# A change to a kernel

A Trainium2 kernel in raw Bass. Each change is traced through the code before it is run; then its result is given, and at the end why.

## The inputs

From the reference program:

~~~python
D_MODEL = 2048
BATCH = 1
SEQ = 256
DEPTH = 1
D_MIX = D_MODEL
D_POOL = D_MIX // 2
POOL_WINDOWS = (2, 4, 8, 16)
N_POOL_GROUPS = len(POOL_WINDOWS)
POOL_GROUP = D_POOL // N_POOL_GROUPS
D_ATTN = D_MIX - D_POOL
HEAD_DIM = 128
N_HEADS = D_ATTN // HEAD_DIM
IDX_HEADS = 16
IDX_DIM = 64
TOPK_MAX = 256
Q_BLOCK = 128
D_FF = 5632
CONV_WIDTH = 3
EPS = 1e-6
D_IN = D_POOL + 3 * D_ATTN + IDX_HEADS * IDX_DIM + IDX_DIM + IDX_HEADS
DEPTH_2 = 2
N_MIXERS = 2
N_FOX_LAYERS = (DEPTH_2 + 1) // 2
N_RET_LAYERS = DEPTH_2 // 2
FOX_HEAD_DIM = 128
FOX_HEADS = D_MODEL // FOX_HEAD_DIM
FOX_WIDTH = FOX_HEADS * FOX_HEAD_DIM
FOX_BLOCK = 128
FOX_IN_COLS = 4 * FOX_WIDTH + FOX_HEADS
RET_QK_DIM = 256
RET_HEADS = D_MODEL // RET_QK_DIM
RET_V_DIM = 2 * RET_QK_DIM
RET_QK_WIDTH = RET_HEADS * RET_QK_DIM
RET_V_WIDTH = RET_HEADS * RET_V_DIM
RET_CHUNK = 128
RET_IN_COLS = 2 * RET_QK_WIDTH + 2 * RET_V_WIDTH
ROPE_BASE = 10000.0
LN_EPS = 1e-5
GN_EPS = 1e-6
QK_EPS = 1e-6
def setup_inputs(seed=0):
    out = dict(first_inputs(seed))
    for name, value in second_inputs(seed + 1).items():
        if name != "x":
            out[name + "_2"] = value
    return out
def setup_inputs(seed=0):
    import zlib
    import numpy as np
    out = dict(_drawn_inputs(seed))
    spreads = {}
    factors = {'pool_scale': 4.675,
     'q_norm_g': 8.0,
     'k_norm_g': 8.0,
     'ffn_norm_g': 4.061,
     'conv_b': 8.0,
     'fox_b_f_2': 3.858,
     'fox_q_gain_2': 8.0,
     'fox_k_gain_2': 8.0}
    for name, (base, spread) in spreads.items():
        noise = np.random.default_rng([zlib.crc32(name.encode()), seed]).standard_normal(out[name].shape)
        drawn = base * np.exp(spread * noise) if base else spread * noise
        out[name] = jnp.asarray(drawn.astype(out[name].dtype))
    for name, factor in factors.items():
        out[name] = (out[name] * factor).astype(out[name].dtype)
    return out
~~~

## The kernel

This version passes the check below. Parts that the changes do not touch are left out, as marked.

~~~python
import numpy as np
import concourse.bass as bass
from concourse import mybir
from contextlib import ExitStack
F32 = mybir.dt.float32
F32R = mybir.dt.float32r
ALU = mybir.AluOpType
ACT = mybir.ActivationFunctionType
AX = mybir.AxisListType.X
P = 128
S = 256
TOK = S // P
# ... lines 13 to 85 left out
    def at(self, k=0, times=1):
        v = (self.base + k) * times
        return v if self.i is None else self.i * (self.per * times) + v
# ... lines 89 to 94 left out
def constants():
# ... lines 96 to 99 left out
    first = np.ones((len(POOL_W), POOL_HEAD), np.float32)
# ... lines 101 to 110 left out
    return {
# ... lines 112 to 115 left out
        "decay": np.ascontiguousarray(dec.reshape(P, -1), dtype=np.float32),
    }
def mixers_kernel(nc, x, x_cols, w_in_narrow, fox_w_forget, w_in, pool_w, w_out, w_up, w_down, fox_w_in, fox_b_f, fox_w_out,
# ... lines 119 to 121 left out
    with ctx:
        def sb(name, shape, dt=F32):
            return ctx.enter_context(nc.sbuf_tensor(name, shape, dt))
        def sem(name):
            return ctx.enter_context(nc.semaphore(name))
# ... lines 127 to 137 left out
        qk_at = nc.sbuf_base
# ... lines 139 to 142 left out
        s_sb = sb("s_sb", [P, 3 * P])
# ... lines 144 to 167 left out
        tq = heads[:].rearrange("p (b c) -> p b c", b=2)
        c_nat = sb("c_nat", [P, TOK * FOX_HEADS])
        cT = qT[0:FOX_HEADS, 1, :]
        stats = sb("stats", [P, TOK, 4, 6])
        mv = sb("mv", [P, TOK, 2])
        row_sums = sb("row_sums", [P, TOK, NOUT])
        row_stat = sb("row_stat", [P, TOK, 4])
        ln_sums, ln_squares = sb("ln_sums", [P, TOK, NOUT]), sb("ln_squares", [P, TOK, NOUT])
        ln_stat = sb("ln_stat", [P, 4, TOK])
        spare = z[:, 4:6, :, :].rearrange("p b t c -> p (b t c)")
        pool_in = z[:, 2:6, :, :].rearrange("p b t c -> p (b t c)")[:, 0:8 * (S + 2)].rearrange("p (f s) -> p f s", f=8)
        sum_odd = tmp[:, 0:4 * (S + 8)].rearrange("p (f s) -> p f s", f=4)
        sum_even = qk[:].rearrange("p t h c -> p (t h c)")[:, 0:4 * (S + 4)].rearrange("p (f s) -> p f s", f=4)
        gate_cols = z[:, 3, :, :].rearrange("p t c -> p (t c)").rearrange("p (f s) -> p f s", f=GROUP)
        kwT, wT, diag, rbc = (spare[:, (2 + k) * S:(3 + k) * S] for k in range(4))
        fT = spare[0:FOX_HEADS, 0:5 * S].rearrange("p (a s) -> p a s", a=5)
        table = sb("table", [P, RET_HEADS * 3 * P])
        rel = table[:, 12 * P:18 * P].rearrange("p (b c) -> p b c", b=2)
        isc = table[:, 18 * P:21 * P]
        kiT = table[:, 21 * P:23 * P]
        arena_at = nc.sbuf_base
        arena = sb("arena", [P, 6144 + KT])
        def part(at, *shape):
            n = int(np.prod(shape))
            names = "abc"[:len(shape)]
            kw = dict(zip(names, shape))
            return arena[:, at:at + n].rearrange(f"p ({' '.join(names)}) -> p {' '.join(names)}", **kw)
        qiT, poolT, pw = part(0, 8, S), part(2048, 8, S), part(4096 + KT, 8, 256)
        up = [part(a * 4 * (S + 2), 4, S + 2) for a in range(2)]
        conv = [part(2064 + a * 4 * S, 4, S) for a in range(2)]
        th = part(4112, 4, S)
        gbc = part(0, 2, D)
        att_gain, xT = arena[:, 0:KT], part(KT, KT, S)
        decay_rows = arena[:, 0:FOX_HEADS * S]
        c_dram = nc.dram_tensor("forget_sums", [FOX_HEADS, S], F32)
        rp = arena[:, 4096:6144]
        up_turned = z[:, 2:4, :, :].rearrange("p a t (f b c) -> p a t f b c", f=4, b=P // QUAD)
        qkT = qk[:].rearrange("p t h c -> p (t h c)").rearrange("p (g s) -> p g s", g=8)
        def squares_of(buffer):
            return buffer.rearrange("p (t g b c) -> p t g b c", t=TOK, g=8, b=P // QUAD)
        fox_turned, ret_turned = squares_of(spare), squares_of(rp)
        gate_turned = z[:, 4, :, :].rearrange("p t (f b c) -> p t f b c", f=GROUP, b=P // QUAD)
        y_turned = z[:, 4:6, :, :].rearrange("p h t (k b c) -> p h t k b c", k=4, b=P // QUAD)
        y_cols = heads[:].rearrange("p (k s) -> p k s", k=4)
        def square(squares, k, g0, n):
            b, a = k % 4, k // 4
            out = qkT[QUAD * b:QUAD * (b + 1), g0:g0 + n, :].rearrange("p g (t a c) -> p t a g c", t=TOK, a=4)[:, :, a]
            return out, squares[QUAD * a:QUAD * (a + 1), :, g0:g0 + n, b, :]
        def rounded(name, at, *shape):
            return nc.alloc_sbuf_tensor_at(name, [P, *shape], F32R, offset=at)
# ... lines 218 to 224 stand in the diff
        M = [mix_banks[:, b, :] for b in range(4)]
        G_FFN, G_POOL, G_Q, G_K, G_FQ, G_FK, G_LG, G_LB = 0, 16, 24, 25, 26, 27, 28, 44
        G_FOX4 = 60
        VECTORS = 68
        raw_full = [sem(f"raw_full{k}") for k in range(RAW)]
        hi_done, lo_done = sem("hi_done"), sem("lo_done")
        used = sem("used")
        drained = [sem("drained0"), sem("drained1")]
        x_full, c_full = [sem(f"x_full{k}") for k in range(CH)], sem("c_full")
        rows_full = sem("rows_full")
        g_full, v_full, b_full = sem("g_full"), sem("v_full"), sem("b_full")
        first_raw, first_x, first_hi, first_lo = (sem("first_" + n) for n in ("raw", "x", "hi", "lo"))
        second_raw = sem("second_raw")
        xn_ready = sem("xn_ready")
        ssq_done = sem("ssq_done")
        xt_mm, xt_hi, xt_lo = sem("xt_mm"), sem("xt_hi"), sem("xt_lo")
        ones_set, first_row = sem("ones_set"), sem("first_row")
        dve = sem("dve_chain")
        dve_n = [0]
        idx_mm, qi_copied = sem("idx_mm"), sem("qi_copied")
        half_done, half_copied, half_out = sem("half_done"), sem("half_copied"), sem("half_out")
        rel_mm, rel_sb, rel_add = sem("rel_mm"), sem("rel_sb"), sem("rel_add")
        d_full, rbc_mm, rbc_sb, ki_part, ki_full, w_full = (sem(n) for n in (
            "diag_full", "rbc_mm", "rbc_sb", "ki_part", "ki_full", "w_full"))
        xt_aff, ln_centred, ln_scaled = (sem(n) for n in ("xt_aff", "ln_centred", "ln_scaled"))
        ln_shift, ln_row, ln_square = sem("ln_shift"), sem("ln_row"), sem("ln_square")
        ln_first_t, ln_first_hi, ln_first_aff, ln_first_lo = (sem("ln_first_" + n) for n in ("t", "hi", "aff", "lo"))
        f_rows = sem("f_rows")
        c_ready, out_ready = sem("c_ready"), sem("out_ready")
        pooled, py_mm, py_hi, py_lo = (sem(n) for n in ("pooled", "py_mm", "py_hi", "py_lo"))
        out_sem = sem("out_sem")
        row_mm, row_add, row_mean = sem("row_mm"), sem("row_add"), sem("row_mean")
        row_var, row_eps, row_pow, row_centred = (sem("row_" + n) for n in ("var", "eps", "pow", "centred"))
        f_step, f_mm = sem("f_step"), sem("f_mm")
        want, got, added, pc = sem("power_want"), sem("power_got"), sem("power_added"), sem("power_const")
        W_RET = 4 + FOX_GROUPS + 1
        class Att:
            def __init__(self, p):
                self.gated = sem(p + "gated")
                self.tanh = sem(p + "tanh")
                self.masked, self.inverse = sem(p + "masked"), sem(p + "inverse")
                if p == "fox_":
                    self.turned, self.q_moved, self.k_moved = (sem(p + n) for n in ("turned", "q_moved", "k_moved"))
                    self.gate_moved = sem(p + "gate_moved")
                else:
                    self.normed, self.qk_mm, self.qk_sb = (sem(p + n) for n in ("normed", "qk_mm", "qk_sb"))
                self.biased = sem(p + "biased")
                self.s_mm, self.maxed, self.exped = sem(p + "s_mm"), sem(p + "maxed"), sem(p + "exped")
                self.p_mm, self.p_sb = sem(p + "p_mm"), sem(p + "p_sb")
                self.normal, self.y_sb = sem(p + "normal"), sem(p + "y_sb")
                self.y_mm, self.y_hi, self.y_lo = sem(p + "y_mm"), sem(p + "y_hi"), sem(p + "y_lo")
        att, fox = Att("att_"), Att("fox_")
        r_rot, r_gated, r_tanh = sem("r_rot"), sem("r_gated"), sem("r_tanh")
        r_chain, r_rot_chain, fox_norm = sem("r_chain"), sem("r_rot_chain"), sem("fox_norm")
        ln_full = sem("ln_full")
        r_turned, r_qk_act, r_s_mm, r_st, r_o_mm = (sem("r_" + n) for n in ("turned", "qk_act", "s_mm", "st", "o_mm"))
        r_qk_lo = sem("r_qk_lo")
        r_v_lo, r_s_parts = sem("r_v_lo"), sem("r_s_parts")
        r_t, r_y, r_y_mm, r_hi, r_lo = (sem("r_" + n) for n in ("t", "y", "y_mm", "hi", "lo"))
        r_y_turned, r_y_moved = sem("r_y_turned"), sem("r_y_moved")
        u_turned, u_up, u_aff, u_c1, u_conv = ([sem(f"u_{n}{a}") for a in range(2)]
                                               for n in ("turned", "up", "aff", "c1", "conv"))
        u_copied = sem("u_copied")
        u_tanh, u_r, u_act, u_hi, u_lo = (sem("u_" + n) for n in ("tanh", "r", "act", "hi", "lo"))
        def flat(a):
            return a.rearrange("p f s -> p (f s)")
        def tiles(w):
            return w.rearrange("(k p) c -> p k c", p=P)
        w_in_v, w_out_v, w_up_v, w_down_v = tiles(w_in), tiles(w_out), tiles(w_up), tiles(w_down)
        fox_in_v, fox_out_v = fox_w_in.rearrange("j (k p) c -> p (j k) c", p=P), tiles(fox_w_out[0])
        ret_in_v, ret_out_v = tiles(ret_w_in[0]), tiles(ret_w_out[0])
        def block_out(eng, blk):
            eng.wait_ge(drained[blk.base % 2], blk.plus(2).over(2).at())
        def all_out(eng, blk):
            eng.wait_ge(drained[0], blk.plus(1).over(2).at())
            eng.wait_ge(drained[1], blk.over(2).at())
        def parts(g):
            j = g.base - (TOTAL - HELD)
            if g.i is None and 0 <= j < HELD - SPLIT:
                hi, lo, k = (y_hi, y_lo, 4 * j) if j < 2 else (x_hi, x_lo, 4 * j)
                return (a[:, k:k + 4, :].rearrange("p k s -> p (k s)") for a in (hi, lo))
            return w_hi[:, g.base % SPLIT, :], w_lo[:, g.base % SPLIT, :]
        def row_bank(nb):
            return acc[(nb // 2 + RET_B) % 2][nb % 2][:]
        block = ctx.enter_context(nc.Block())
        @block.sync
        def _(sp):
            def chunk(g, src, kk=KC, n=COL):
                if g.base >= RAW or g.i is not None:
                    sp.wait_ge(lo_done, g.at(1 - RAW))
                slot = g.base % RAW
                sp.dma_start(raw[:, slot, 0:kk * n].rearrange("p (k c) -> p k c", k=kk), src)\
                    .then_inc(raw_full[slot], 16)
            def in_block(g, w_v, c0, n=COL, kk=KC, first=0):
                for c in range(first, KT // kk):
                    chunk(g.plus(c), w_v[:, c * kk:(c + 1) * kk, bass.ds(c0, n)], kk, n)
                return g.plus(KT // kk)
            def out_blocks(g, w_v, k0, kt):
                for n in range(NOUT):
                    for c in range(kt // KC):
                        chunk(g.plus(n * (kt // KC) + c),
                              w_v[:, bass.ds(k0 + c * KC, KC), n * COL:(n + 1) * COL])
                return g.plus(NOUT * kt // KC)
            x_v = x[0].rearrange("(t p) d -> p t d", p=P)
            g = Count(0)
            xc_v = x_cols[:, KT:].rearrange("p (k s) -> p k s", k=KT)
            def x_rows(k):
                c = slice(k * COL, (k + 1) * COL)
                sp.dma_start(res[:, :, c], x_v[:, :, c]).then_inc(rows_full, 16)
            for k, s in ((0, first_raw), (1, raw_full[0])):
# ... lines 335 to 410 left out
        def _(pool):
            def load(dst, src, s):
                pool.dma_start(dst, src).then_inc(s, 16)
            def power(k, o, i_, eps, folded=0):
# ... lines 415 to 417 left out
                nc.gpsimd.tensor_tensor(o, i_, pconst[:, c:c + 1].to_broadcast([P, n]), ALU.add).then_inc(added, 1)
# ... lines 419 to 472 left out
            for t in range(TOK):
                pool.wait_ge(row_var, t + 1)
                var = row_stat[:, t, 2:3] if t == 0 else mv[:, 1, 1:2]
                nc.gpsimd.tensor_tensor(row_stat[:, t, 2:3], var, pconst[:, 1:2], ALU.add)\
# ... lines 477 to 481 left out
        def _(pe):
            def mm(o, l, r, start, stop):
                return nc.tensor.matmul(o, l, r, start=start, stop=stop)
            def chunk(g, b, lhs_hi, lhs_lo, k0, first, last, kk=KC, n=COL, banks=None):
                pe.wait_ge(lo_done, g.at(1))
                slot = g.base % SPLIT
                for k in range(kk):
                    wh = w_hi[:, slot, k * n:(k + 1) * n]
                    wl = w_lo[:, slot, k * n:(k + 1) * n]
                    for t in range(TOK):
# ... lines 492 to 494 left out
                        mm(o, xh, wh, first and k == 0, False)
                        mm(o, xh, wl, False, False)
                        done = mm(o, xl, wh, False, last and k == kk - 1)
                done.then_inc(used, 1)
            def high_first(g, b, c):
                pe.wait_ge(lo_done, g.at(1))
                slot = g.base % SPLIT
                def high(k):
                    for t in range(TOK):
                        xh = x_hi[:, KC * c + k, t * P:(t + 1) * P]
                        mm(acc[b][t][:], xh, w_hi[:, slot, k * COL:(k + 1) * COL], c == 0 and k == 0, False)
                        mm(acc[b][t][:], xh, w_lo[:, slot, k * COL:(k + 1) * COL], False, False)
                def low(k):
                    for t in range(TOK):
                        done = mm(acc[b][t][:], x_lo[:, KC * c + k, t * P:(t + 1) * P],
# ... lines 510 to 552 left out
            def xt(phase, j):
# ... lines 554 to 561 left out
                for k in range(2):
                    for t in range(TOK):
                        apart = phase == 3 and j == 0
                        c = t * P if apart else k * S + t * P
                        done = nc.tensor.transpose(M[3 * k if apart else j % 4][:, c:c + P],
                                                   res[:, t, (2 * j + k) * P:(2 * j + k + 1) * P], ident[:])
                    if apart and k == 0:
                        done.then_inc(ln_first_t, 1)
                done.then_inc(xt_mm, 1)
            def warm(n, lhs, rhs):
                for _ in range(n):
                    mm(M[2][:, 0:P], lhs, rhs, True, True)
            def last_rows(g, blk, y0):
# ... lines 575 to 577 left out
                for t in range(TOK):
                    for k in range(KC):
                        wh, wl = w_hi[:, slot, k * COL:(k + 1) * COL], w_lo[:, slot, k * COL:(k + 1) * COL]
                        yh, yl = y_hi[:, y0 + k, t * P:(t + 1) * P], y_lo[:, y0 + k, t * P:(t + 1) * P]
                        mm(acc[par][t][:], yh, wh, k == 0, False)
                        mm(acc[par][t][:], yh, wl, False, False)
                        done = mm(acc[par][t][:], yl, wh, False, k == KC - 1)
# ... lines 585 to 594 left out
            def narrow_block(g, blk, n, kk):
# ... lines 596 to 598 left out
                for c in range(KT // kk):
                    pe.wait_ge(lo_done, g.at(c + 1))
                    slot = (g.base + c) % SPLIT
                    for k in range(kk):
                        wh, wl = w_hi[:, slot, k * n:k * n + P], w_lo[:, slot, k * n:k * n + P]
                        t = c * kk + k
                        mm(o, wh, x_hi[:, t, :], t == 0, False)
                        mm(o, wl, x_hi[:, t, :], False, False)
                        done = mm(o, wh, x_lo[:, t, :], False, t == KT - 1)
                    done.then_inc(used, 1)
            def forget_block(g, blk):
# ... lines 610 to 614 left out
                for k in range(KT):
                    w = w_hi[:, g.base % SPLIT, k * FORGET_PAD:k * FORGET_PAD + n]
                    mm(o, w, x_hi[:, k, :], k == 0, False)
                    done = mm(o, w, x_lo[:, k, :], False, k == KT - 1)
                done.then_inc(used, 1)
            none = lambda s: None
            def att_step(A, what, n, h, group, blk0):
# ... lines 622 to 632 left out
                elif what == "S":
# ... lines 634 to 641 left out
                    for t in range(TOK):
                        o = M[1][:, t * P:(1 + 2 * t) * P]
                        done = mm(o, q[:, t * P:(t + 1) * P], k[:, 0:(t + 1) * P], True, True)
# ... lines 645 to 652 left out
                elif what == "V":
# ... lines 654 to 659 left out
                    mm(M[3][:, 0:S], v[:, 0, :], pT[:, 0:2 * P], True, False)
                    mm(M[3][:, P:S], v[:, 1, :], pT[:, 2 * P:3 * P], False, True).then_inc(A.y_mm, 1)
            ATT_AT = {0: "T", 1: "S", 3: "PT", 4: "V"}
            def att_slots(A, n, group, blk0, stride=STRIDE, late=0):
                def step(s):
                    for h in range(GROUP):
                        if s - late - stride * h in ATT_AT:
                            att_step(A, ATT_AT[s - late - stride * h], n.plus(h), h, group, blk0)
# ... lines 668 to 679 left out
            def columns_block(g, free, banks, step, slot=0, phase=None, halved=False, first=FIRST_HALF):
                def part(c, order):
                    at = (g.base + c) % SPLIT
                    for n, (k, half) in enumerate(order):
# ... lines 684 to 690 left out
                        for f in (2 * half, 2 * half + 1):
                            cols_of = slice(k * COL + f * P, k * COL + (f + 1) * P)
                            o = banks[:, f, :].rearrange("p (a s) -> p a s", a=2)
                            if kt > 0:
                                mm(o[:, 0, :], w_lo[:, at, cols_of], x_hi[:, kt, :], False, False)
                            done = mm(o, w_hi[:, at, cols_of], x_both[:, :, kt, :], kt == 0, kt == KT - 1)
                            if kt == 0:
                                mm(o[:, 0, :], w_lo[:, at, cols_of], x_hi[:, kt, :], False, False)
                    return done
                def long_first(c):
                    at = (g.base + c) % SPLIT
                    def high(k):
                        kt = c * KC + k
                        for f in range(NOUT):
                            w = w_hi[:, at, k * COL + f * P:k * COL + (f + 1) * P]
                            mm(banks[:, f, :].rearrange("p (a s) -> p a s", a=2), w, x_both[:, :, kt, :], kt == 0, False)
                    def low(k):
                        for f in range(NOUT):
                            w = w_lo[:, at, k * COL + f * P:k * COL + (f + 1) * P]
                            done = mm(banks[:, f, 0:S], w, x_hi[:, c * KC + k, :], False, False)
# ... lines 711 to 752 left out
            def spread(s):
                if s == 13:
                    pe.wait_ge(v_full, 16)
                    pe.wait_ge(d_full, 1)
                    mm(acc[1][0][:, 0:S], ones[:], diag, True, True).then_inc(rbc_mm, 1)
# ... lines 758 to 760 left out
            def indexer(s):
# ... lines 762 to 776 left out
                for t in range(TOK):
                    for h in pair:
                        half = slice(IDX_DIM * (h % 2), IDX_DIM * (h % 2 + 1))
                        done = mm(M[h % 2][:, t * P:(1 + 2 * t) * P], qiT[half, h // 2, t * P:(t + 1) * P],
# ... lines 781 to 785 left out
            def pool_step(s):
                t = s - POOL_AT
                if 0 <= t < 8:
# ... lines 789 to 794 left out
                    for k in range(2):
                        done = mm(M[t % 2][:, 0:S], pw[:, 2 * (t // 2) + k, (t % 2) * P:(t % 2 + 1) * P],
# ... lines 797 to 810 left out
            def scales(s):
                if s == 4:
                    pe.wait_ge(d_full, 2)
                    mm(M[3][:, 0:S], ones[:], diag, True, True).then_inc(rbc_mm, 1)
# ... lines 815 to 826 left out
                    ffn_pair(Count(FFN_0 + FFN_IN + (d - 1) * per, per, i), Count(FFN_B + 2 + (d - 1) * 6, 6, i),
                             Count(d, 1, i).at(), d == 1)
            g, blk = Count(FOX_0 - 2 * FFN_OUT - FFN_IN), Count(FOX_B - 14)
            in_block(g, blk, none, 0)
            columns_block(g.plus(8), [[(rbc_sb, 2)], []], mix_banks, none)
            pe.wait_ge(u_lo, PAIRS - 1)
            out_blocks(g.plus(16), blk.plus(2), 4, 4, none, 0)
            pe.wait_ge(u_lo, PAIRS)
            out_blocks(Count(FOX_0 - FFN_OUT), Count(FOX_B - 8), 0, 2, none, 0)
            pe.wait_ge(u_lo, PAIRS + 1)
            last_out(Count(FOX_0 - 4), Count(FOX_B - 4), 2, 2)
            def forget(s):
                if s == 11:
                    pe.wait_ge(c_ready, 1)
                    pe.wait_ge(xt_lo, 24)
                    for t in range(TOK):
                        done = nc.tensor.transpose(M[0][:, t * 16:(t + 1) * 16], cT[:, t * P:(t + 1) * P],
                                                   ident[0:FOX_HEADS, 0:FOX_HEADS])
                    done.then_inc(f_mm, 1)
            in_block(Count(FOX_0), Count(FOX_B), none, 0, build=2)
            forget_block(Count(FOX_0 + 8), Count(FOX_B + 1))
            def gate_block(g, blk, step, slot):
                columns_block(g, [[blk.plus(-2)], [blk.plus(-1)]], acc_banks, step, slot, halved=True, first=blk.base % 2)
            for b in range(1, 3):
                in_block(Count(FOX_0 + 1 + 8 * b), Count(FOX_B + 1 + b), forget, 8 * b)
            in_block(Count(FOX_0 + 25), Count(FOX_B + 4), forget, 24)
            per = FOX_IN + FOX_OUT
            def fox_group(i):
                g = Count(FOX_0 + 1 + FOX_IN - per, per, i)
                blk = Count(FOX_B + 5 - FOX_PER, FOX_PER, i)
                n = Count(-4, 4, i)
                step = att_slots(fox, n, Count(i - 1), blk, STRIDE, HEAD_LATE[i])
                for b in range(3):
                    in_block(g.plus(8 * b), blk.plus(b), step, 8 * b)
                if i < FOX_GROUPS - 1:
                    in_block(g.plus(24), blk.plus(3), step, 24)
                    pe.wait_ge(fox.y_lo, n.at(4))
                    out_blocks(g.plus(32), blk.plus(4), 0, 4, none, 0)
                    return
                gate_block(g.plus(24), blk.plus(3), step, 24)
                pe.wait_ge(fox.y_lo, n.at(4))
                step = att_slots(fox, Count(FOX_HEADS - 4), Count(FOX_GROUPS - 1), blk.plus(5), TAIL_STRIDE)
                att_tail(g.plus(32), blk.plus(5), 0, step, 4, (fox.y_lo, FOX_HEADS), 3)
            for i in range(1, FOX_GROUPS):
                fox_group(i)
            def ret_step(what, n, h, group, blk0, tail):
                if what == "S":
                    if h == 0:
                        all_out(pe, blk0)
# ... lines 876 to 887 stand in the diff
                    pe.wait_ge(r_v_lo, n.at(1))
                    if h > 0:
                        pe.wait_ge(r_t, n.at())
                    for c, bank, t in ((0, 0, 0), (1, 1, 0), (2, 1, 1)):
                        sh, sl = s_hi[:, c * P:(c + 1) * P], s_lo[:, c * P:(c + 1) * P]
                        vh, vl = v_hi[:, h, t, :], v_lo[:, h, t, :]
                        mm(M[bank][:], sh, vh, c < 2, False)
                        mm(M[bank][:], sh, vl, False, False)
                        done = mm(M[bank][:], sl, vh, False, c != 1)
                    done.then_inc(r_o_mm, 1)
                elif what == "Y":
                    pe.wait_ge(r_y, n.at(1))
                    for k in range(4):
                        for t in range(TOK):
                            c = (k % 2) * S + t * P
                            done = nc.tensor.transpose(M[2 + k // 2][:, c:c + P], y_sb[:, t, k * P:(k + 1) * P], ident[:])
                    done.then_inc(r_y_mm, 1)
            def ret_slots(n, group, blk0, tail=False):
                at, stride = ({2: "S", 4: "O", 7: "Y"}, RET_TAIL_STRIDE) if tail else ({2: "S", 4: "O"}, RET_STRIDE)
                def step(s):
                    for h in range(RET_PAIR):
                        if s - stride * h in at:
                            ret_step(at[s - stride * h], n.plus(h), h, group, blk0, tail)
                return step
            warm(WARM_NORM, ident[:], ident[:])
            xt(3, 0)
            xt(3, 1)
            in_block(Count(RET_0), Count(RET_B), none, 0, build=3)
            for b in range(1, 6):
                if b >= 4:
                    pe.wait_ge(r_v_lo, b - 3)
                in_block(Count(RET_0 + 8 * b), Count(RET_B + b), none, 8 * b)
            per = RET_IN + RET_OUT
            def ret_group(i):
                last = i is None
                g = Count(RET_0 + RET_IN - per, per, i) if not last else Count(TOTAL - 2 * RET_OUT - RET_IN)
                blk = Count(RET_B + 6 - 10, 10, i) if not last else Count(RET_B + 10 * RET_GROUPS - 14)
                group = Count(-1, 1, i) if not last else Count(RET_GROUPS - 2)
                n = Count(-2, 2, i) if not last else Count(RET_HEADS - 4)
                step = ret_slots(n, group, blk)
                for b in range(6):
                    if b >= 4:
                        pe.wait_ge(r_v_lo, n.at(b - 1))
                    in_block(g.plus(8 * b), blk.plus(b), step, 8 * b)
                pe.wait_ge(r_lo, n.at(2))
                step = none
                if last:
                    step = ret_slots(Count(RET_HEADS - 2), Count(RET_GROUPS - 1), blk.plus(6), True)
                out_blocks(g.plus(48), blk.plus(6), 0, 8, step, 0)
# ... lines 937 to 946 left out
            def rows_out(t, nb):
# ... lines 948 to 952 left out
                for c in range(2):
# ... lines 954 to 957 left out
                    for k in range(KC):
# ... lines 959 to 961 left out
                        mm(o, xh, wh, kt == 4, False)
                        mm(o, xh, wl, False, False)
                        done = mm(o, xl, wh, False, kt == 7)
# ... lines 965 to 969 left out
        def _(act):
# ... lines 971 to 1059 left out
            def att_step(A, what, n, h, gq, gk):
# ... lines 1061 to 1066 left out
                elif what == "P":
# ... lines 1068 to 1070 left out
                    for t in range(TOK):
                        c = slice(t * P, (1 + 2 * t) * P)
                        done = a_(p_sb[:, c], s_sb[:, c], ACT.Exp, bias=nmax[:, t:t + 1], accum_out=sums[:, t:t + 1])
# ... lines 1074 to 1079 left out
            def att_slots(A, n, gq, gk, y0, gated, stride=STRIDE, late=0):
                def step(s):
                    s = s - late
# ... lines 1083 to 1104 left out
            def ret_move(group):
                def step(s):
# ... lines 1107 to 1113 left out
                    if s == QK_HI_AT:
                        act.wait_ge(r_qk_act, group.at(0, 2) + 1)
                        for g in range(0, 8, 4):
                            done = a_(qk_hi[:, g:g + 4, :], qkT[:, g:g + 4, :], ACT.Copy)
# ... lines 1118 to 1142 left out
            def by_halves(j):
                for k in range(KC):
# ... lines 1145 to 1149 left out
                    c = slice(k * COL, (k + 1) * COL)
# ... lines 1151 to 1481 left out
        def _(v):
# ... lines 1483 to 1508 left out
            def split_part(g, n):
                v.wait_ge(hi_done, g.at(1))
                hi, lo = parts(g)
                c = slice(n * COL, (n + 1) * COL)
# ... lines 1513 to 1515 left out
            def add_out(g, blk, nb, sums_too=False, banks=None):
# ... lines 1517 to 1520 left out
                for t in range(TOK):
                    c = slice(nb * COL, (nb + 1) * COL)
                    if sums_too:
                        done = add_and_sum(t, nb, acc[par][t][:])
                    else:
                        done = V.tensor_tensor(res[:, t, c], acc[par][t] if banks is None else banks[:, 2 * par + t, :],
                                               res[:, t, c], ALU.add)
                done.then_inc(drained[par], 1)
            def add_and_sum(t, nb, o):
                c = slice(nb * COL, (nb + 1) * COL)
                return V.scalar_tensor_tensor(res[:, t, c], o, 1.0, res[:, t, c], ALU.mult, ALU.add,
# ... lines 1532 to 1586 left out
            def ln_moments(k):
                mean, away = mv[:, :, 0:1].rearrange("p t o -> p (t o)"), ln_stat[:, 2, :]
                link(V.tensor_reduce(ln_stat[:, 1, :], ln_sums[:], AX, ALU.add))
                link(V.scalar_tensor_tensor(away, ln_stat[:, 1, :], D ** -1.5, ln_stat[:, 0, :], ALU.mult, ALU.add))
                link(V.scalar_tensor_tensor(away, away, float(D), away, ALU.mult, ALU.mult))
                v.wait_ge(ln_square, 1)
                link(V.tensor_reduce(ln_stat[:, 3, :], ln_squares[:, :, 0:NOUT - 1], AX, ALU.add))
                link(V.scalar_tensor_tensor(away, ln_stat[:, 3, :], LN_EPS, away, ALU.add, ALU.subtract))
                V.tensor_scalar(mean, ln_stat[:, 1, :], 1.0 / D, None, ALU.mult)
                v.wait_ge(ln_square, 2)
                V.tensor_tensor(mv[:, :, 1:2].rearrange("p t o -> p (t o)"),
                                ln_squares[:, :, NOUT - 1:NOUT].rearrange("p t o -> p (t o)"), away, ALU.add)\
                    .then_inc(want, 1)
                v.wait_ge(want, k + 1)
            def norm_qk(A, link, part, zr, k):
                t = part % 2
                q = z[:, 0:2, t, :]
                if part < 2:
# ... lines 1605 to 1608 left out
                    done = V.tensor_reduce(ssq[:, 8 * t:8 * t + 8], sq.rearrange("p (h c) -> p h c", c=HD), AX, ALU.add)
# ... lines 1610 to 1626 left out
            def att_slots(A, n, y0, forget, head0, mask, stride=STRIDE, late=0):
                def one(h, r):
                    m = n.plus(h)
                    if r == 0 and forget:
                        for t in range(TOK):
                            c = slice(t * P, (1 + 2 * t) * P)
# ... lines 1633 to 1635 left out
                    elif r == 1:
# ... lines 1637 to 1641 left out
                        for t in range(TOK):
                            c = slice(t * P, (1 + 2 * t) * P)
                            if forget:
                                sc = c_nat[:, bass.ds(head0 + (t * FOX_HEADS + h), 1)]
                                done = V.scalar_tensor_tensor(s_sb[:, c], M[1][:, c], sc, mask[:, c], ALU.add, ALU.add)
                            else:
                                done = V.scalar_tensor_tensor(s_sb[:, c], M[1][:, c], HD ** -0.5, mask[:, c], ALU.mult, ALU.add)
                        Chain(A.masked, m, 1).link(done)
                        for t in range(TOK):
                            done = V.reduce_max(nmax[:, t:t + 1], s_sb[:, t * P:(1 + 2 * t) * P], AX, negate=True)
                        done.then_inc(A.maxed, 1)
                    elif r == 2:
                        v.wait_ge(A.exped, m.at(1))
                        Chain(A.inverse, m, 1).link(V.reciprocal(rinv[:], sums[:]))
                        for t in range(TOK):
                            c = slice(t * P, (1 + 2 * t) * P)
# ... lines 1658 to 1670 left out
                def step(s, parts=range(6)):
                    s = s - late
# ... lines 1673 to 1723 left out
            def by_halves(j):
                for k in range(KC):
# ... lines 1726 to 1736 left out
                    c = slice(k * COL, (k + 1) * COL)
                    V.tensor_tensor(w_lo[:, j, c], raw[:, j, c], w_hi[:, j, c], ALU.subtract)\
                        .then_inc(lo_done if k else first_lo, 1)
            def qi_sum(b, banks):
                v.wait_ge(qi_copied, b + 1)
                q = qiT[:, 4 * b:4 * b + 4, :]
                V.tensor_tensor(q, banks[:, :, 0:S], q, ALU.add).then_inc(drained[b], 1)
# ... lines 1744 to 1761 left out
            def indexer(s):
# ... lines 1763 to 1778 left out
                for h in INDEX_AT.get(s, ()):
# ... lines 1780 to 1782 left out
                    for t in range(TOK):
                        c = slice(t * P, (1 + 2 * t) * P)
                        done = V.scalar_tensor_tensor(isc[:, c], rel[:, h % 2, c], w_idx[:, t, h:h + 1], isc[:, c],
                                                      ALU.mult, ALU.add)
# ... lines 1787 to 1789 left out
            def pool_sum(b, n):
# ... lines 1791 to 1793 left out
                V.tensor_tensor(u, acc_banks[:, f:f + 2, 0:S], u, ALU.add)\
# ... lines 1795 to 1799 left out
            def topk(s):
                if s == 0:
                    v.wait_ge(rel_add, 16)
                    v.wait_ge(c_full, 16 * 5)
                    link(V.tensor_tensor(isc, isc, causal[:], ALU.add))
                if s < 16 and s % 2 == 0:
                    for t in range(TOK):
                        c = slice(t * P, (1 + 2 * t) * P)
                        done = V.max(top8[:, t, :], isc[:, c])
                    link(done)
                elif s < 16:
                    for t in range(TOK):
                        c = slice(t * P, (1 + 2 * t) * P)
# ... lines 1813 to 1820 left out
            def doubled(out, pad, a, a_pad, step, f=0):
                def at(x, p, back=0):
                    return x[:, f:4, p - back:p - back + S]
                link(V.tensor_tensor(at(out, pad), at(a, a_pad), at(a, a_pad, step), ALU.add))
# ... lines 1825 to 1891 left out
            def columns_out(blk):
                v.wait_ge(u_copied, 1)
                u = up[1][:, :, 2:S + 2]
                V.tensor_tensor(u, mix_banks[:, :, 0:S], u, ALU.add).then_inc(drained[blk.base % 2], 1)
# ... lines 1896 to 1907 left out
            def taps_of(pair, a, half):
                fs = (2 * half, 2 * half + 1)
                v.wait_ge(u_aff[a], pair.at(0, 2) + half + 1)
                for f in fs:
                    done = V.scalar_tensor_tensor(conv[a][:, f, :], up[a][:, f, 1:S + 1], tap(pair, a, f, 1),
                                                  conv[a][:, f, :], ALU.mult, ALU.add)
                done.then_inc(u_c1[a], 1)
                v.wait_ge(u_c1[a], pair.at(0, 2) + half + 1)
                for f in fs:
                    done = V.scalar_tensor_tensor(conv[a][:, f, :], up[a][:, f, 0:S], tap(pair, a, f, 0),
                                                  conv[a][:, f, :], ALU.mult, ALU.add)
                done.then_inc(u_conv[a], 1)
            def gated(pair):
                v.wait_ge(u_tanh, pair.at(1))
                V.scalar_tensor_tensor(flat(th), flat(th), 1.0, flat(conv[0]), ALU.add, ALU.mult).then_inc(u_r, 1)
# ... lines 1923 to 1927 left out
            def low(n, y0, f=0, nf=4):
                v.wait_ge(u_hi, n.at(1))
                at = slice(y0 + f, y0 + f + nf)
# ... lines 1931 to 2027 left out
            V.scalar_tensor_tensor(fT[:, 0, :], acc[par][0][0:FOX_HEADS, 0:S], bfc[:, 0:1], fT[:, 3, :],
                                   ALU.add, ALU.add).then_inc(drained[par], 1)
            block_out(v, Count(FOX_B + 1))
            def forget(s):
                if s == 10:
                    v.wait_ge(f_step, 4)
                    link(V.scalar_tensor_tensor(fT[:, 3, :], fT[:, 0, :], 0.0, fT[:, 2, :], ALU.min, ALU.subtract))
                    V.tensor_tensor_scan(cT, fT[:, 3, :], fT[:, 4, :], 0.0, ALU.add, ALU.add).then_inc(c_ready, 1)
# ... lines 2036 to 2054 left out
            def gate(t_sem, g_sem, zb, n):
                v.wait_ge(t_sem, n)
                t = z[:, zb, :, :].rearrange("p t c -> p (t c)")
                V.scalar_tensor_tensor(t, tmp[:, 0:TOK * COL], 1.0, t, ALU.add, ALU.mult).then_inc(g_sem, 1)
# ... lines 2059 to 2071 left out
            def gate_sum(blk, n):
# ... lines 2073 to 2075 left out
                V.tensor_tensor(half, acc_banks[:, 2 * par:2 * par + 2, 0:S], half, ALU.add).then_inc(drained[par], 1)
# ... lines 2077 to 2114 left out
            V.tensor_scalar(tq[:, 0, S:2 * S], M[3][:, 0:S], column(G_LG, 1), column(G_LB, 1), ALU.mult, ALU.add)\
                .then_inc(ln_first_aff, 1)
            v.wait_ge(ln_first_hi, 1)
            link(V.tensor_scalar(tq[:, 0, 0:S], M[0][:, 0:S], column(G_LG, 0), column(G_LB, 0), ALU.mult, ALU.add))
            V.tensor_tensor(x_lo[:, 0, :], tq[:, 0, 0:S], x_hi[:, 0, :], ALU.subtract).then_inc(ln_first_lo, 1)
            v.wait_ge(xt_hi, 25)
            V.tensor_tensor(x_lo[:, 1, :], tq[:, 0, S:2 * S], x_hi[:, 1, :], ALU.subtract).then_inc(xt_lo, 1)
            normalise(COL, COL)
            xt_out(3, 1)
            split(g, 2)
            xt_out(3, 2)
            normalise(2 * COL, COL)
            def rotate(group, zr):
                ch = Chain(r_rot_chain, group, 7)
                def step(s):
                    if s == QK_LO_AT:
                        v.wait_ge(r_qk_act, group.at(1, 2))
                        for x in range(0, 8, 4):
                            done = V.tensor_tensor(qk_lo[:, x:x + 4, :], qkT[:, x:x + 4, :], qk_hi[:, x:x + 4, :], ALU.subtract)
                        done.then_inc(r_qk_lo, 1)
                    if s in (26, 28):
                        t = (s - 26) // 2
                        V.transpose(ret_turned[:, t].rearrange("p g b c -> p (g b c)"),
                                    qk[:, t, :, :].rearrange("p h c -> p (h c)")).then_inc(r_turned, 1)
                    if s not in (18, 20, 22, 24):
                        return
                    a, t = (s - 18) // 4, (s - 18) // 2 % 2
                    if s == 18:
                        block_out(v, zr)
                    m = rp.rearrange("p (x a h c) -> p x a h c", x=4, a=2, h=2)
                    src = z[:, a, t, :].rearrange("p (h f c) -> p h f c", h=2, f=2)
                    cos = rot[:, 0, t:t + 1, :].to_broadcast([P, 2, P])
                    sin = rot[:, 1, t:t + 1, :].to_broadcast([P, 2, P])
                    V.tensor_tensor(m[:, 0, a], src[:, :, 0, :], cos, ALU.mult)
                    V.tensor_tensor(m[:, 1, a], src[:, :, 1, :], sin, ALU.mult)
                    V.tensor_tensor(m[:, 2, a], src[:, :, 0, :], sin, ALU.mult)
                    ch.link(V.tensor_tensor(m[:, 3, a], src[:, :, 1, :], cos, ALU.mult))
                    dst = qk[:, t, 4 * a:4 * a + 4, :].rearrange("p (h f) c -> p h f c", h=2)
                    V.tensor_tensor(dst[:, :, 0, :], m[:, 0, a], m[:, 1, a], ALU.subtract)
                    done = V.tensor_tensor(dst[:, :, 1, :], m[:, 2, a], m[:, 3, a], ALU.add)
                    if s < 24:
                        ch.link(done)
                    else:
                        done.then_inc(r_rot, 1)
                        v.wait_ge(r_rot, group.at(1))
                return step
            def ret_slots(n, head0, tail=False):
                yh, yl, stride = (x_hi, x_lo, RET_TAIL_STRIDE) if tail else (y_hi, y_lo, RET_STRIDE)
                def step(s):
                    for h in range(RET_PAIR):
                        one(h, s - stride * h)
                def one(h, r):
                    m = n.plus(h)
                    if r == 2:
                        v.wait_ge(r_s_mm, m.at(1))
# ... lines 2170 to 2178 stand in the diff
                        if h > 0:
                            v.wait_ge(r_y, m.at())
                        ch = Chain(r_chain, m, 1)
                        for t in range(TOK):
                            done = V.bn_stats(stats[:, t, 0, :], M[t][:])
                        ch.link(done)
                        V.memset(small[:, 3:4], 0.0)
                        for t in range(TOK):
                            done = V.bn_aggr(mv[:, t, :], stats[:, t, 0, :])
                        power(m.plus(W_RET), done)
                        for t in range(TOK):
                            done = V.scalar_tensor_tensor(tmp[:, (2 + t) * COL:(3 + t) * COL], M[t][:], mv[:, t, 0:1],
                                                          z[:, 4 + h, t, :], ALU.subtract, ALU.mult)
                        done.then_inc(r_t, 1)
                    elif r == 7 and not tail:
                        v.wait_ge(r_y, m.at(1))
                        for t in range(TOK):
                            done = V.transpose(z[:, 4 + h, t, :], y_sb[:, t, :])
                        done.then_inc(r_y_turned, 1)
                    elif r == Y_PART_AT and not tail:
                        v.wait_ge(r_hi, m.at(1))
                        V.scalar_tensor_tensor(yl[:, 4 * h:4 * h + 4, :], y_cols, 0.5, yh[:, 4 * h:4 * h + 4, :],
                                               ALU.mult, ALU.subtract).then_inc(r_lo, 1)
                    elif r == 7:
                        v.wait_ge(r_hi, m.at(1))
                        for k in range(2):
                            t = 4 * h + 2 * k
                            done = V.scalar_tensor_tensor(yl[:, t:t + 2, :].rearrange("p k s -> p (k s)"), M[2 + k][:], 0.5,
                                                          yh[:, t:t + 2, :].rearrange("p k s -> p (k s)"),
                                                          ALU.mult, ALU.subtract)
                        done.then_inc(r_lo, 1)
                return step
            def value_low(blk):
                def step(s):
                    if s in (V_LO_AT, V_LO_AT + 8):
                        h = (s - V_LO_AT) // 8
                        block_out(v, blk.plus(h))
                        for t in range(TOK):
                            done = V.tensor_tensor(v_lo[:, h, t, :], acc[blk.plus(h).base % 2][t][:], v_hi[:, h, t, :], ALU.subtract)
                        done.then_inc(r_v_lo, 1)
                return step
            v.wait_ge(b_full, 32)
            g = Count(RET_0)
            first_block(3, g)
            v.wait_ge(xn_ready, NOUT + 1)
            def residual(s):
                if s in (8, 10, 12, 14):
                    t = (s - 8) // 4
                    if s == 8:
                        v.wait_ge(xt_mm, 24)
# ... lines 2229 to 2231 left out
                    else:
                        link(V.scalar_tensor_tensor(res[:, t, :], gbc[:, 1, :], ALPHA, res[:, t, :], ALU.mult, ALU.add))
# ... lines 2234 to 2258 left out
            def row_add_out(t, nb):
                v.wait_ge(row_mm, NOUT * t + nb + 1)
                c = slice(nb * COL, (nb + 1) * COL)
                if t == 0:
                    V.scalar_tensor_tensor(res[:, t, c], row_bank(nb), 1.0, res[:, t, c], ALU.mult, ALU.add,
                                           accum_out=row_sums[:, t, nb:nb + 1]).then_inc(row_add, 1)
                    return
                V.tensor_tensor(res[:, t, c], row_bank(nb), res[:, t, c], ALU.add).then_inc(row_add, 1)
# ... lines 2267 to 2271 left out
            def row_means(t):
                v.wait_ge(row_add, NOUT * (t + 1))
                V.tensor_reduce(row_stat[:, t, 0:1], row_sums[:, t, :], AX, ALU.add).then_inc(row_mean, 1)
# ... lines 2275 to 2283 left out
            def row_scale(k):
# ... lines 2285 to 2289 left out
                V.scalar_tensor_tensor(res[:, t, c:c + n], centred(t, c, n), row_stat[:, t, 3:4], gbc[:, 1, c:c + n],
                                       ALU.mult, ALU.add).then_inc(out_ready, 1)
# ... lines 2292 to 2351 left out
~~~

## The check

Each version is built for the chip and then run in the instruction-level simulator with its race detector on. The run must end, and the outputs must be finite and agree with the reference within bounds. A version can fail by a data race, a semaphore race, a deadlock, NaN or inf, wrong values, a read of memory that it has not written, or a refusal by the build. The simulator fills memory that was never written with NaN and refuses most reads of bytes that still belong to an earlier tile.

## Change 1, to the kernel above

~~~diff
--- before.py
+++ after.py
@@ -218,7 +218,10 @@
         v_hi = rounded("v_hi", z_at + 2 * TOK * COL * 4, RET_PAIR, TOK, COL)
         v_lo = rounded("v_lo", arena_at, RET_PAIR, TOK, COL)
         s_hi, s_lo = (rounded(n, arena_at + D * 4 + k * 3 * P * 4, 3 * P) for k, n in enumerate(("s_hi", "s_lo")))
-        qk_hi, qk_lo = rounded("qk_hi", arena_at + 4096 * 4, 8, S), rounded("qk_lo", qk_at, 8, S)
+        apart = (arena_at - qk_at) // 4 + 4096
+        qk_parts = rounded("qk_parts", arena_at + (4096 + 8 * S - 2 * apart) * 4, 2, apart)[:, :, apart - 8 * S:]\
+            .rearrange("p a (g s) -> p a g s", g=8)
+        qk_lo, qk_hi = qk_parts[:, 0, :, :], qk_parts[:, 1, :, :]
         acc_banks = ctx.enter_context(nc.psum_tensor("acc", [P, 4, COL], F32))
         mix_banks = ctx.enter_context(nc.psum_tensor("mix", [P, 4, COL], F32))
         acc = [[acc_banks[:, 2 * b + t, :] for t in range(TOK)] for b in range(2)]
@@ -876,12 +879,17 @@
                     pe.wait_ge(r_qk_lo, group.at(1))
                     if h > 0 and tail:
                         pe.wait_ge(r_lo, n.at())
-                    for o, keys, queries in ((M[2][:, 0:S], slice(0, P), slice(0, S)), (M[2][:, S:S + P], slice(P, S), slice(P, S))):
-                        for dt in range(2):
-                            q, k = 2 * h + dt, 4 + 2 * h + dt
-                            mm(o, qk_hi[:, k, keys], qk_hi[:, q, queries], dt == 0, False)
-                            mm(o, qk_hi[:, k, keys], qk_lo[:, q, queries], False, False)
-                            done = mm(o, qk_lo[:, k, keys], qk_hi[:, q, queries], False, dt == 1)
+                    early, late = slice(0, P), slice(P, S)
+                    low_high = M[2][:, S:2 * S].rearrange("p (a s) -> p a s", a=2)
+                    for dt in range(2):
+                        q, k = 2 * h + dt, 4 + 2 * h + dt
+                        mm(M[2][:, 0:S], qk_hi[:, k, early], qk_hi[:, q, :], dt == 0, False)
+                        mm(M[2][:, 0:S], qk_hi[:, k, early], qk_lo[:, q, :], False, False)
+                        mm(M[2][:, 0:S], qk_lo[:, k, early], qk_hi[:, q, :], False, dt == 1)
+                    for dt in range(2):
+                        q, k = 2 * h + dt, 4 + 2 * h + dt
+                        mm(low_high, qk_hi[:, k, late], qk_parts[:, :, q, late], dt == 0, False)
+                        done = mm(low_high[:, 0, :], qk_lo[:, k, late], qk_hi[:, q, late], False, dt == 1)
                     done.then_inc(r_s_mm, 1)
                 elif what == "O":
                     pe.wait_ge(r_st, n.at(1))
@@ -2170,9 +2178,15 @@
                         if h > 0:
                             v.wait_ge(r_o_mm, m.at())
                         decay = table[:, bass.ds((head0 + h) * (3 * P), 3 * P)]
-                        V.tensor_tensor(s_hi[:], M[2][:, 0:3 * P], decay, ALU.mult)
-                        V.tensor_tensor(s_sb[:], M[2][:, 0:3 * P], decay, ALU.mult).then_inc(r_s_parts, 1)
-                        v.wait_ge(r_s_parts, m.at(1))
+                        V.tensor_copy(s_sb[:, S:], M[2][:, S + P:2 * S]).then_inc(r_s_parts, 1)
+                        V.tensor_tensor(s_hi[:, 0:S], M[2][:, 0:S], decay[:, 0:S], ALU.mult)
+                        V.tensor_tensor(s_sb[:, 0:S], M[2][:, 0:S], decay[:, 0:S], ALU.mult)
+                        v.wait_ge(r_s_parts, m.at(0, 3) + 1)
+                        V.tensor_tensor(s_sb[:, S:], M[2][:, S:S + P], s_sb[:, S:], ALU.add).then_inc(r_s_parts, 1)
+                        v.wait_ge(r_s_parts, m.at(0, 3) + 2)
+                        V.tensor_tensor(s_hi[:, S:], s_sb[:, S:], decay[:, S:], ALU.mult)
+                        V.tensor_tensor(s_sb[:, S:], s_sb[:, S:], decay[:, S:], ALU.mult).then_inc(r_s_parts, 1)
+                        v.wait_ge(r_s_parts, m.at(1, 3))
                         V.tensor_tensor(s_lo[:], s_sb[:], s_hi[:], ALU.subtract).then_inc(r_st, 1)
                     elif r == 4:
                         v.wait_ge(r_o_mm, m.at(1))
~~~

### Trace

1. Hunks in order.
   - Hunk 1 replaces the two tensors `qk_hi` (at `arena_at + 4096 * 4`) and `qk_lo` (at `qk_at`) with one F32R tensor `qk_parts` of shape [P, 2, apart], sliced to its last 8·S columns. `qk_lo` is row 0 and `qk_hi` is row 1.
   - Hunk 2 is PE step "S". M[2] columns 0:256 keep the early-key scores. The late-key scores split over M[2] columns 256:384 and 384:512. `r_s_mm` is incremented on the last matmul.
   - Hunk 3 is Vector part r == 2. It is now one copy, one add, four multiplies and one subtract over `s_sb`, `s_hi`, `s_lo`. `r_s_parts` rises by 3 per head instead of 1.

2. Do the new views name the old bytes? Let A = apart, so 4A = arena_at − qk_at + 16384. The tensor starts at arena_at + (6144 − 2A)·4. Row 0, column A − 2048, lies at arena_at + (4096 − A)·4 = qk_at, the old `qk_lo`. Row 1, column A − 2048, is 2A − 2048 words past the start, so arena_at + 16384, the old `qk_hi`. Both views end as before, and the tensor's end is arena_at + 24576, inside the arena of 6144 + KT words. The addresses agree exactly.

3. Can the start be negative? It equals 2·qk_at − arena_at − 8192 bytes. The allocations between `qk_at` and the arena are partly left out, and so are those before, so the total cannot be formed. Before it there must be room for large things such as `res` (16 KiB), `x_hi` and `x_lo` (32 KiB), z (24 KiB) and the weight slots, if they stand there; the order is unseen. If the start is non-negative, 2A words fit under arena_at + 24576, so A is near 26000 at most and the step fits 16 bits (the Trainium skill on SBUF names 32768 as the first failing step). This place stays a residual risk.

4. Is the moving operand legal? `qk_parts[:, :, q, late]` has partition dimension 128, then step A count 2, then step 1 count 128. That is 256 moving columns. The step A stays within the partition and inside the tensor's own 2A-word row. The dtype is F32R on both operands. The output `low_high` is M[2][:, 256:512] as 2 × 128, ending at column 512, exactly one 2 KiB bank. The shapes match.

5. Who writes those bytes first? ACT writes `qk_hi[:, g:g + 4, :]` with an ACT.Copy under the same name, now a view. Vector writes `qk_lo[:, x:x + 4, :]` after `v.wait_ge(r_qk_act, group.at(1, 2))` and increments `r_qk_lo`. PE executes `pe.wait_ge(r_qk_lo, group.at(1))` before the matmuls, so both halves have been written when the combined read begins. The gap between the halves is never addressed. Could it race with writers of the buffers lying there? The access pattern names only the 128 words of each half, so no byte of the gap is read.

6. Matmul arithmetic, h = 0. At dt = 0, q = 0 and k = 4; at dt = 1, q = 1 and k = 5. At h = 1, q = 2, 3 and k = 6, 7. Early: hi·hi, hi·lo, lo·hi over 0:256, with start only at dt = 0, the same three terms as before. Late: row 0 of the moving operand is lo, so `low_high[:, 0]` receives k_hi·q_lo and `low_high[:, 1]` receives k_hi·q_hi. Then `low_high[:, 0, :]` gains k_lo·q_hi. The sum of the halves is the old three-term sum.

7. Do the written bits spoil a partial sum? The late start at dt = 0 clears the bits of the whole bank, including 0:256. The early group has already issued all six of its matmuls, and only bits are cleared, not data (the Trainium skill on PSUM). The late start then sets bits on columns 256:512. Its k_lo matmul adds at 256:384; at dt = 1 both halves add. No matmul returns to 0:256, so nothing is overwritten.

8. Columns 384:512 are never covered by a matmul with stop set, since the final one covers only `low_high[:, 0, :]`. Does that matter? The same skill page measures `last_mm` as without effect. The passing "V" step also leaves M[3][:, 0:P] covered only by a matmul with stop False. This raises no fault.

9. Who else holds columns 384:512? The tail "Y" step transposes into M[2] up to column 512. The next "S" keeps `pe.wait_ge(r_lo, n.at())` for h > 0 and tail, and `r_lo` follows the Vector reads of `M[2 + k]` as well as the `r_hi` wait. For the remaining neighbours the old writes to the same bank already needed the same release; lines before the diff's context are left out.

10. Vector part, head m, by hand. The wait on `r_s_mm` at m + 1 covers all matmuls, which complete in order. The copy reads M[2][:, 384:512] into `s_sb[:, 256:384]`, 128 columns each, giving `r_s_parts` 3m + 1. Two multiplies treat columns 0:256. The wait `m.at(0, 3) + 1` is 3m + 1, met by the copy alone. The add takes M[2][:, 256:384] and `s_sb[:, S:]`, one PSUM input only, and gives 3m + 2. The wait for 3m + 2 precedes both late multiplies. The second gives 3m + 3, and `m.at(1, 3)` is 3(m + 1). For m = 0 the values are 1, 2, 3; for m = 3 they are 10, 11, 12; for m = 7 they are 22, 23, 24. With a loop index, `at` scales `per` by 3 too, so the loop form agrees. All increments come from Vector in queue order, so no other increment can meet these waits.

11. Same-engine hazards. The copy's result is read only after +1, the add's after +2, and `s_lo` reads after +3. The `s_hi[:, 0:S]` and `s_sb[:, 0:S]` writes have no increment, but they precede the add and multiplies in a strict FIFO whose later increment is waited on. The late `s_sb` multiply overwrites what the `s_hi` multiply just read. That is write-after-read: elements stream in order and the next operation starts after the earlier input is consumed (the skill's Vector page), so the earlier values are taken. In-place use has equal input and output patterns, with no shifted overlap.

12. Release to others. `s_hi` is rewritten only after the kept `v.wait_ge(r_o_mm, m.at())` for h > 0. PE "O" waits for `r_st`, incremented after the third `r_s_parts` wait, so all M[2] reads have ended before the following scores whenever "O" precedes the next "S". The O-then-S order depends on RET_STRIDE, unprinted and unchanged. No extra engine touches the bank.

13. Operand details: `decay[:, 0:S]` and `decay[:, S:]` slice a view of 384 columns, giving 256 and 128. The split rule holds: `s_hi` rounds score·decay to F32R, `s_sb` holds the same product in fp32, and the difference is exact as before. The decay is applied to the complete late sum.

14. Weighing: no certain fault appears in values, counts or order. The riskiest new access is the combined moving read `qk_parts[:, :, q, late]`, closed by `pe.wait_ge(r_qk_lo, group.at(1))` and by the address algebra of step 2. Left over are the tensor's start offset and the builder's handling of a slice on the `bass.ds` view. The forecast is a pass.

Verdict before the run: it passes the check (chance of passing: 79 in 100).

### Result

The version passed the check. It also gave the right result on a Trainium2 chip.

## Why change 1 passed

A near version was refused by the build:

~~~text
AssertionError: tensor_tensor: in0 and in1 cannot both be in PSUM; an instruction reads at most one non-scalar input from PSUM (copy one to SBUF first)
  line 1884, in step: one(s)
  line 1884, in step: one(s)
  line 2173, in step: one(h, s - stride * h)
  line 2180, in one: V.tensor_tensor(M[2][:, S:S + P], M[2][:, S:S + P], M[2][:, S + P:2 * S], ALU.add).then_inc(r_s_sum, 1)
~~~

From that version to this one (the hunks that bear on the fault; 2 others are left out):

~~~diff
--- before.py
+++ after.py
@@ -2178,10 +2178,14 @@
                         if h > 0:
                             v.wait_ge(r_o_mm, m.at())
-                        V.tensor_tensor(M[2][:, S:S + P], M[2][:, S:S + P], M[2][:, S + P:2 * S], ALU.add).then_inc(r_s_sum, 1)
-                        v.wait_ge(r_s_sum, m.at(1))
                         decay = table[:, bass.ds((head0 + h) * (3 * P), 3 * P)]
-                        V.tensor_tensor(s_hi[:], M[2][:, 0:3 * P], decay, ALU.mult)
-                        V.tensor_tensor(s_sb[:], M[2][:, 0:3 * P], decay, ALU.mult).then_inc(r_s_parts, 1)
-                        v.wait_ge(r_s_parts, m.at(1))
+                        V.tensor_copy(s_sb[:, S:], M[2][:, S + P:2 * S]).then_inc(r_s_parts, 1)
+                        V.tensor_tensor(s_hi[:, 0:S], M[2][:, 0:S], decay[:, 0:S], ALU.mult)
+                        V.tensor_tensor(s_sb[:, 0:S], M[2][:, 0:S], decay[:, 0:S], ALU.mult)
+                        v.wait_ge(r_s_parts, m.at(0, 3) + 1)
+                        V.tensor_tensor(s_sb[:, S:], M[2][:, S:S + P], s_sb[:, S:], ALU.add).then_inc(r_s_parts, 1)
+                        v.wait_ge(r_s_parts, m.at(0, 3) + 2)
+                        V.tensor_tensor(s_hi[:, S:], s_sb[:, S:], decay[:, S:], ALU.mult)
+                        V.tensor_tensor(s_sb[:, S:], s_sb[:, S:], decay[:, S:], ALU.mult).then_inc(r_s_parts, 1)
+                        v.wait_ge(r_s_parts, m.at(1, 3))
                         V.tensor_tensor(s_lo[:], s_sb[:], s_hi[:], ALU.subtract).then_inc(r_st, 1)
                     elif r == 4:
~~~

The late-key score is now the sum of two parts of one PSUM bank, M[2] columns 256:384 and 384:512. That addition is the easiest place to break. The near version did it with `V.tensor_tensor(M[2][:, S:S + P], M[2][:, S:S + P], M[2][:, S + P:2 * S], ALU.add)`, whose two tensor inputs both lie in PSUM. The message names that line and states the builder's rule: at most one non-scalar input from PSUM. The PSUM page of the Trainium skill agrees, saying that trn2 reads the second input as zeros without an error, which here would drop k_hi·q_hi (chip effect not run).

This version first executes `V.tensor_copy(s_sb[:, S:], M[2][:, S + P:2 * S])`, then `V.tensor_tensor(s_sb[:, S:], M[2][:, S:S + P], s_sb[:, S:], ALU.add)`, with one input in each memory. The wait `m.at(0, 3) + 1` orders the copy before the add, `+ 2` orders the sum before the late multiplies, and `m.at(1, 3)` orders the products before `s_lo`. With three increments per head these are 1, 2, 3 for head 0 and 22, 23, 24 for head 7.

The other delicate part, the joint view, lands on the old addresses: row 0 ends up at `qk_at` and row 1 at `arena_at + 4096 * 4`.

The trace in hindsight. Step 10 decided it: it checked "one PSUM input only", the rule that the refused add broke, and the three waits per head. Steps 2, 6 and 7 soundly closed the addresses, the product terms and the written bits.

Step 11 claims more than the Vector page gives: "the next operation starts after the earlier input is consumed". That page adds that a next operation which is not held starts earlier. The result shows no fault from the in-place multiply after the `s_hi` multiply.

Step 3 left the tensor's start offset open because allocations are left out, and step 14 added the slice on the `bass.ds` view; the successful build settles both. Step 9 leaned on left-out lines for the bank's release, and step 12 on the unprinted `RET_STRIDE`; the passing run reported no race there.

To carry over. When a change splits a matmul's partial sums over two PSUM regions and adds them on Vector, check that each adding instruction takes at most one tensor input from PSUM, and that the copy to SBUF is waited on before the add reads it.
